# Pipelining the first block's normalisation and the last block's output rows by pairs of row tiles, with separate PSUM banks for the first block's projections

A Trainium2 kernel in raw Bass, reviewed for correctness before it was run.

## The reference

~~~python
import jax, jax.numpy as jnp
from jax import lax
import numpy as np
D_MODEL = 1024
BATCH = 1
SEQ = 2048
DEPTH = 1
CHUNK = 64
HEAD_DIM = 64
RMS_EPS = 1e-6
NEG_INF = -1e30
A_HEADS = 8
A_WIDTH = A_HEADS * HEAD_DIM
A_LEFT_CHUNKS = 8
A_BAND = (A_LEFT_CHUNKS + 1) * CHUNK
REL_CLIP = 256
REL_TABLE = 2 * REL_CLIP + 1
B_Q_HEADS = 8
B_KV_HEADS = 2
B_GROUP = B_Q_HEADS // B_KV_HEADS
B_WIDTH = B_Q_HEADS * HEAD_DIM
B_KV_WIDTH = B_KV_HEADS * HEAD_DIM
B_WINDOW = 128
B_WINDOW_CHUNKS = B_WINDOW // CHUNK
B_BAND = B_WINDOW_CHUNKS * CHUNK
N_BRANCHES = 2
IN_WIDTHS = (A_WIDTH, A_WIDTH, A_WIDTH, A_WIDTH,
             B_WIDTH, B_KV_WIDTH, B_KV_WIDTH, B_WIDTH,
             N_BRANCHES * D_MODEL)
IN_COLS = int(sum(IN_WIDTHS))
IN_SPLITS = [int(v) for v in np.cumsum(IN_WIDTHS)[:-1]]
ATTN_SCALE = HEAD_DIM ** -0.5
kernel_name = "hybrid_chunked_relbias_swa_sink_gated"
def rms_norm(x, g):
    xf = x.astype(jnp.float32)
    y = xf * lax.rsqrt(jnp.mean(xf * xf, axis=-1, keepdims=True) + RMS_EPS)
    return (y * g.astype(jnp.float32)).astype(x.dtype)
def chunk_band(t, n_left):
    b, s = t.shape[:2]
    nc = s // CHUNK
    tc = t.reshape((b, nc, CHUNK) + t.shape[2:])
    pad = [(0, 0), (n_left, 0)] + [(0, 0)] * (tc.ndim - 2)
    tp = jnp.pad(tc, pad)
    return jnp.concatenate([tp[:, j:j + nc] for j in range(n_left + 1)], axis=2)
def band_valid(nc, n_left):
    c = jnp.arange(nc)[:, None]
    j = jnp.arange(n_left + 1)[None, :]
    return jnp.repeat((c - n_left + j) >= 0, CHUNK, axis=1)
def alibi_slopes(n):
    start = 2.0 ** (-8.0 / n)
    return np.asarray([start ** (h + 1) for h in range(n)], dtype=np.float32)
def chunked_relbias_attention(q, k, v, rel_bias):
    b, s, h, d = q.shape
    nc = s // CHUNK
    qc = q.reshape(b, nc, CHUNK, h, d)
    kb = chunk_band(k, A_LEFT_CHUNKS)
    vb = chunk_band(v, A_LEFT_CHUNKS)
    scores = jnp.einsum('bnqhd,bnkhd->bhnqk', qc, kb,
                        preferred_element_type=jnp.float32) * ATTN_SCALE
    dist = np.arange(CHUNK)[:, None] + A_LEFT_CHUNKS * CHUNK - np.arange(A_BAND)[None, :]
    idx = np.clip(dist, -REL_CLIP, REL_CLIP) + REL_CLIP
    bias = rel_bias.astype(jnp.float32)[:, idx]
    scores = scores + bias[:, None]
    valid = band_valid(nc, A_LEFT_CHUNKS)
    scores = jnp.where(valid[None, None, :, None, :], scores, NEG_INF)
    p = jax.nn.softmax(scores, axis=-1)
    out = jnp.einsum('bhnqk,bnkhd->bnqhd', p.astype(v.dtype), vb)
    return out.reshape(b, s, h * d)
def sliding_window_gqa_sinks(q, k, v, sinks):
    b, s, hq, d = q.shape
    nc = s // CHUNK
    qc = q.reshape(b, nc, CHUNK, B_KV_HEADS, B_GROUP, d)
    kb = chunk_band(k, B_WINDOW_CHUNKS - 1)
    vb = chunk_band(v, B_WINDOW_CHUNKS - 1)
    scores = jnp.einsum('bnqkgd,bnskd->bkgnqs', qc, kb,
                        preferred_element_type=jnp.float32) * ATTN_SCALE
    slopes = jnp.asarray(alibi_slopes(B_Q_HEADS)).reshape(B_KV_HEADS, B_GROUP)
    dist = np.abs(np.arange(CHUNK)[:, None] + (B_WINDOW_CHUNKS - 1) * CHUNK
                  - np.arange(B_BAND)[None, :]).astype(np.float32)
    scores = scores - slopes[:, :, None, None, None] * jnp.asarray(dist)
    valid = band_valid(nc, B_WINDOW_CHUNKS - 1)
    scores = jnp.where(valid[None, None, None, :, None, :], scores, NEG_INF)
    sink = sinks.astype(jnp.float32).reshape(B_KV_HEADS, B_GROUP)[None, :, :, None, None, None]
    m = jnp.maximum(jnp.max(scores, axis=-1, keepdims=True), sink)
    e = jnp.exp(scores - m)
    p = e / (jnp.sum(e, axis=-1, keepdims=True) + jnp.exp(sink - m))
    out = jnp.einsum('bkgnqs,bnskd->bnqkgd', p.astype(v.dtype), vb)
    return out.reshape(b, s, hq * d)
def hybrid_layer(x, g_pre, w_in, rel_bias, sinks, w_branch_a, w_branch_b, w_out, g_post):
    b, s, _ = x.shape
    h = rms_norm(x, g_pre)
    proj = h @ w_in
    qa, ka, va, za, qb, kb, vb, zb, gl = jnp.split(proj, IN_SPLITS, axis=-1)
    ya = chunked_relbias_attention(qa.reshape(b, s, A_HEADS, HEAD_DIM),
                                   ka.reshape(b, s, A_HEADS, HEAD_DIM),
                                   va.reshape(b, s, A_HEADS, HEAD_DIM), rel_bias)
    ya = ya * jax.nn.silu(za)
    yb = sliding_window_gqa_sinks(qb.reshape(b, s, B_Q_HEADS, HEAD_DIM),
                                  kb.reshape(b, s, B_KV_HEADS, HEAD_DIM),
                                  vb.reshape(b, s, B_KV_HEADS, HEAD_DIM), sinks)
    yb = yb * jax.nn.silu(zb)
    gates = jax.nn.sigmoid(gl.astype(jnp.float32)).astype(x.dtype).reshape(b, s, N_BRANCHES, D_MODEL)
    merged = gates[:, :, 0] * (ya @ w_branch_a) + gates[:, :, 1] * (yb @ w_branch_b)
    out = merged @ w_out
    return x + rms_norm(out, g_post)
def setup_inputs(seed: int = 0) -> dict:
    key = jax.random.key(seed)
    ks = jax.random.split(key, 10)
    f32 = jnp.float32
    x = jax.random.normal(ks[0], (BATCH, SEQ, D_MODEL), f32)
    g_pre = 1.0 + 0.05 * jax.random.normal(ks[1], (DEPTH, D_MODEL), f32)
    w_in = jax.random.normal(ks[2], (DEPTH, D_MODEL, IN_COLS), f32) * D_MODEL ** -0.5
    rel_bias = 0.1 * jax.random.normal(ks[3], (DEPTH, A_HEADS, REL_TABLE), f32)
    sinks = 0.5 * jax.random.normal(ks[4], (DEPTH, B_Q_HEADS), f32)
    w_branch_a = jax.random.normal(ks[5], (DEPTH, A_WIDTH, D_MODEL), f32) * A_WIDTH ** -0.5
    w_branch_b = jax.random.normal(ks[6], (DEPTH, B_WIDTH, D_MODEL), f32) * B_WIDTH ** -0.5
    w_out = jax.random.normal(ks[7], (DEPTH, D_MODEL, D_MODEL), f32) * D_MODEL ** -0.5
    g_post = 1.0 + 0.05 * jax.random.normal(ks[8], (DEPTH, D_MODEL), f32)
    return {"x": x, "g_pre": g_pre, "w_in": w_in, "rel_bias": rel_bias, "sinks": sinks,
            "w_branch_a": w_branch_a, "w_branch_b": w_branch_b, "w_out": w_out,
            "g_post": g_post}
def reference(x, g_pre, w_in, rel_bias, sinks, w_branch_a, w_branch_b, w_out, g_post):
    for l in range(DEPTH):
        x = hybrid_layer(x, g_pre[l], w_in[l], rel_bias[l], sinks[l],
                         w_branch_a[l], w_branch_b[l], w_out[l], g_post[l])
    return x
_drawn_inputs = setup_inputs
def setup_inputs(seed=0):
    import zlib
    import numpy as np
    out = dict(_drawn_inputs(seed))
    spreads = {}
    factors = {'rel_bias': 2.778, 'sinks': 4.803}
    for name, (base, spread) in spreads.items():
        noise = np.random.default_rng([zlib.crc32(name.encode()), seed]).standard_normal(out[name].shape)
        drawn = base * np.exp(spread * noise) if base else spread * noise
        out[name] = __import__('jax').numpy.asarray(drawn.astype(out[name].dtype))
    for name, factor in factors.items():
        out[name] = (out[name] * factor).astype(out[name].dtype)
    return out
~~~

## The kernel before

This version passed the check below.

Parts that the change does not touch are left out, as marked.

~~~python
from contextlib import ExitStack
import concourse.bass as bass
from concourse import mybir
F32 = mybir.dt.float32
F32R = mybir.dt.float32r
ALU = mybir.AluOpType
ACT = mybir.ActivationFunctionType
AX = mybir.AxisListType
P = 128
D = 1024
KT = D // P
HD = 64
CHUNK = 64
NH = 8
HP = NH // 2
BLK = 512
TT = BLK // P
A_TILES = 5
A_KEYS = A_TILES * P
B_KEYS = 3 * CHUNK
REL = 513
REL_ROW = A_KEYS + P
REL_NEAR = REL_ROW - (A_KEYS - 1 - REL // 2)
EPS = 1e-6
MASKED = -1e30
FAR = 1e33
C_QA, C_KA, C_VA, C_ZA, C_QB, C_KB, C_VB, C_ZB, C_G = 0, 512, 1024, 1536, 2048, 2560, 2688, 2816, 3328
U_VA, U_VB, U_KB, U_KA, U_QA, U_QB, U_ZA, U_ZB, U_G, U_M, U_O, UNITS = 0, 4, 5, 6, 10, 14, 18, 22, 26, 42, 50, 58
T_GROUPS = (C_KA, C_QA, C_QB, C_ZA, C_ZB)
STEPS = TT * HP
BANK_VA = (0, 1, 2, 3)
BANK_KB, BANK_VB = 4, 5
BANK_T = (7, 6)
BANK_H = (4, 5, 6, 7) * 2
BANK_PT = (4, 5)
BANK_Y, BANK_G = 6, 7
def slot_fill(u):
    order = [(U_VA, 0, 1), (U_VA + 2, 1, 1), (U_VB, 0, 1)]
    for u0 in range(U_KA, UNITS, 4):
        n = 3 if U_M <= u0 < U_O else 2 if U_QB <= u0 < U_ZA or U_ZB <= u0 < U_G else 1
        order += [(u0, 0, n), (u0 + 2, 1, n)]
    count = [0, 0]
    for first, slot, n in order:
        count[slot] += n
        if first <= u < first + 2:
            return slot, count[slot]
    return count
FILLS = slot_fill(UNITS)
def build_block(nc, x, g_pre, w_in, rel_bias, sinks, w_branch_a, w_branch_b, w_out, g_post, out):
    S = x.shape[1]
    NB = S // BLK
# ... lines 52 to 57 left out
    rel_rows = nc.dram_tensor("rel_rows", (NH, P, REL_ROW), F32, kind="Internal").ap()
    with ExitStack() as ctx:
        def sb(name, shape, dt=F32):
            return ctx.enter_context(nc.sbuf_tensor(name, shape, dt))
        def sem(name):
            return ctx.enter_context(nc.semaphore(name))
# ... lines 64 to 106 left out
        ps = ctx.enter_context(nc.psum_tensor("ps", [P, 8, 512], F32))
# ... lines 108 to 195 left out
        def _(sp):
# ... lines 197 to 218 left out
            def store_rows(b):
                for t in range(TT):
                    sp.wait_ge(added, b * TT + t + 1)
                    sp.dma_start(out_v[b][:, t, :], out_rows[:, t, :]).then_inc(stored, 16)
            def body(b, first, last):
                pair(0, w_rows(w_in_v, 0, C_VA), b, None if first else -2)
                pair(1, w_rows(w_in_v, 4, C_VA), b, None if first else 0)
                pair(0, w_cols(slice(C_KB, C_KB + 256)), b, U_VA + 2)
                sp.wait_ge(hi_ready, b * UNITS + U_VB + 1)
                sp.wait_ge(lo_ready, b * UNITS + U_VB + 1)
                sp.dma_start(raw_cols(0, 1), w_in_v[:, :, C_KA:C_KA + P]).then_inc(ka_full, 16)
                if first:
                    sp.wait_ge(ready["relrow"], 2)
                    sp.dma_start(rel_rows, gates[0:NH, 0:2, :].rearrange("h a n -> h (a n)")[:, 0:REL_ROW]
                                 .unsqueeze(1).broadcast_to([NH, P, REL_ROW])).then_inc(ready["relst"], 16)
                else:
                    store_rows(b - 1)
                sp.wait_ge(hi_ready, b * UNITS + U_KB + 1)
                sp.wait_ge(lo_ready, b * UNITS + U_KB + 1)
                sp.dma_start(raw_cols(0, 0), w_in_v[:, :, C_KA + P:C_KA + 2 * P]).then_inc(raw_full[0], 16)
                for n, c in enumerate(T_GROUPS):
                    if first and n == 1:
                        sp.wait_ge(ready["relst"], 16)
                        sp.dma_start(bias_a[:, :, :], bass.AP(
                            tensor=rel_rows.tensor, offset=P - 1,
                            ap=[[REL_ROW - 1, P], [P * REL_ROW, NH], [1, A_KEYS]])).then_inc(ready["bias"], 16)
                    u0 = U_KA + 4 * n
                    halves = [w_heads(c, 0), w_heads(c, 2)] if c in (C_QB, C_ZB) else \
# ... lines 247 to 257 left out
                for u0 in range(U_M, U_O, 4):
# ... lines 259 to 261 left out
                    if u0 == U_M and not last:
                        sp.wait_ge(yT_hi, b * KT + KT)
                        sp.wait_ge(yT_lo, b * KT + KT)
                        for t in range(TT):
                            sp.dma_start(x_rows[:, t, :], x_v[b + 1][:, t, :]).then_inc(x_full[t], 16)
                for u0 in range(U_O, UNITS, 4):
                    for slot in range(2):
                        if u0 + 2 * slot == UNITS - 2:
# ... lines 270 to 274 left out
                            for t in range(TT):
                                sp.dma_start(x_rows[:, t, :], x_v[b][:, t, :]).then_inc(res_full, 16)
                        pair(slot, w_rows(w_out_v, 4 * slot, 128 * (u0 - U_O)), b, u0 + 2 * slot - 2)
            for t in range(TT):
                sp.dma_start(x_rows[:, t, :], x_v[0][:, t, :]).then_inc(x_full[t], 16)
            sp.dma_start(pa[0:NH, 0, 0, 0:REL], rel_bias[0]).then_inc(ready["rel"], 16)
            with nc.allow_non_contiguous_dma(reason="1024 words, once"):
                sp.dma_start(gpre[:, :], g_pre[0].rearrange("(k p) -> p k", p=P)).then_inc(ready["dma"], 16)
            sp.dma_start(sink[:, :, :].rearrange("p j i -> p (j i)"), sinks[0:1, :].broadcast_to([P, NH])).then_inc(ready["dma"], 16)
            sp.dma_start(gpost[:, :], g_post[0:1, :].broadcast_to([P, D])).then_inc(ready["dma"], 16)
            body(0, True, False)
            with sp.Fori(1, NB - 1) as b:
                body(b, False, False)
            body(NB - 1, False, True)
            store_rows(NB - 1)
            sp.wait_ge(stored, NB * TT * 16)
        @block.gpsimd
        def _(pool):
            def guess(sem, count):
                pool.wait_ge(sem, count)
                pool.tensor_tensor(r0[:, :], var[:, :], mhalf[:, :], ALU.pow).then_inc(pow_done, 1)
            def body(b, first, last):
                if not last:
                    guess(var_x, b + 2)
                guess(var_o, b + 1)
            pool.memset(mhalf[:, :], -0.5).then_inc(ready["mhalf"], 1)
            pool.memset(ident[:, :], 0.0).then_inc(ready["ident0"], 1)
            pool.wait_ge(ready["ident0"], 1)
            pool.affine_select(out=ident[:, :], in_=ident[:, :], compare_op=ALU.not_equal, fill=1.0, base=0,
                               pattern=[[-1, P]], channel_multiplier=1).then_inc(ready["ident"], 1)
            pool.iota(dist_b[:, :], pattern=[[-1, B_KEYS]], base=CHUNK, channel_multiplier=1,
                      allow_small_or_imprecise_dtypes=True).then_inc(ready["dist0"], 1)
            guess(var_x, 1)
            pool.wait_ge(ready["bias"], 16)
            pool.wait_ge(ready["dist1"], 1)
            for n, (place, value) in enumerate([(bias_a[0:HD, :, A_KEYS - CHUNK:A_KEYS], MASKED),
                                                (bias_a[HD:P, :, 0:CHUNK], MASKED),
                                                (dist_b[0:HD, 2 * CHUNK:B_KEYS], FAR),
                                                (dist_b[HD:P, 0:CHUNK], FAR)]):
                if n:
                    pool.wait_ge(ready["mask"], n)
                pool.memset(place, value).then_inc(ready["mask"], 1)
            pool.wait_ge(ready["mask"], 4)
            body(0, True, False)
            with pool.Fori(1, NB - 1) as b:
                body(b, False, False)
            body(NB - 1, False, True)
        @block.scalar
        def _(act):
            def split_hi(b, u, first):
# ... lines 325 to 327 left out
                else:
                    act.wait_ge(raw_full[slot], b * (16 * FILLS[slot]) + fill * 16)
                if not (first and u < 2):
                    act.wait_ge(unit_done, b * UNITS + (u - 1))
                act.activation(part_unit(w_hi, u), raw_unit(u), ACT.Copy).then_inc(hi_ready, 1)
            def x_square(b, t, outs):
                act.wait_ge(x_full[t], b * 16 + 16)
                if outs is not None:
                    act.wait_ge(out_sq, outs)
                if t:
                    act.wait_ge(sq_done, b * TT + t)
                act.activation(squares, x_rows[:, t, :].rearrange("p (a n) -> p a n", a=2), ACT.Square,
                               accum_out=ssx[:, t:t + 1])\
                   .then_inc(sq_done, 1)
            def h_high(b, k):
                for k in range(k, k + HP):
                    act.wait_ge(turned, b * KT + k + 1)
                    act.activation(act_hi[:, k, :], ps[:, BANK_H[k], :], ACT.Copy, scale=gpre[:, k:k + 1])\
                       .then_inc(hT_hi, 1)
            def k_high(dst, src):
                for j in range(2):
                    act.activation(dst(j)[0:HD], src[HD * j:HD * j + HD, :], ACT.Copy).then_inc(k_hi, 1)
            def body(b, first, last):
                def q_high(t, hp):
# ... lines 352 to 354 left out
                    for j in range(2):
                        for half in range(2):
                            act.activation(q_parts[HD * half:HD * half + HD, 0, j, :, :],
                                           q[HD * j:HD * j + HD, hp::HP, t * P:t * P + P], ACT.Copy).then_inc(q_hi, 1)
                def exps(t, hp):
                    s = b * STEPS + t * HP + hp
# ... lines 361 to 374 left out
                def step(i):
# ... lines 376 to 378 left out
                    for j in range(2):
                        act.wait_ge(turn[j], s + 1)
                        act.activation(pa[:, hp % 2, j, 0:m], ps[:, BANK_PT[j], 0:m], ACT.Copy).then_inc(pt_ready[j], 1)
                    if i < STEPS:
                        exps(*divmod(i, HP))
                    if i + 1 < STEPS:
                        q_high(*divmod(i + 1, HP))
                    if i == STEPS:
                        act.wait_ge(yt_read, b * (2 * TT) + 2 * TT - 1)
                        for k in range(HP):
                            act.activation(y_a[:, k, :], zx[:, k, :], ACT.Copy).then_inc(yT_hi, 1)
                    act.wait_ge(unit_done, b * UNITS + (U_G + i))
                    if i == STEPS:
                        act.wait_ge(yt_read, b * (2 * TT) + 2 * TT)
                        for k in range(HP, KT):
                            act.activation(act_hi[:, k, :], zx[:, k, :], ACT.Copy).then_inc(yT_hi, 1)
                        split_hi(b, U_M + 1, first)
                    act.activation(gates[:, i - 1, :], ps[:, BANK_G, :], ACT.Tanh, scale=0.5).then_inc(gate_read, 1)
                    if i < STEPS:
                        split_hi(b, U_G + i + 1, first)
                for u in range(U_G):
                    if U_ZA <= u < U_G:
                        act.wait_ge(unit_done, b * UNITS + u + 1)
                        act.activation(zx[:, u - U_ZA, :], ps[:, BANK_T[u % 2], :], ACT.Tanh, scale=0.5)\
                           .then_inc(tanh_done, 1)
                    if u == U_KB:
                        if not first:
                            act.wait_ge(shifted, b * 7)
                        act.wait_ge(unit_done, b * UNITS + u + 1)
                        k_high(lambda j: k_b[:, j, HD:HD + BLK], ps[:, BANK_KB, :])
                    if U_KA <= u < U_QA:
                        act.wait_ge(unit_done, b * UNITS + u + 1)
                        k_high(lambda j: k_a[:, 2 * (u - U_KA) + j, BLK:2 * BLK], ps[:, BANK_T[u % 2], :])
                    if u == U_ZA + 2:
                        act.wait_ge(proj_read, b * 26 + U_ZA)
                        q_high(0, 0)
                    split_hi(b, u + 2, first)
# ... lines 416 to 420 left out
                for c in range(KT):
                    split_hi(b, U_M + c + 2, first)
                    act.wait_ge(m_sum, b * KT + c + 1)
                    act.activation(hi_r[:, c, :], pa[:, c % 2, 0, 0:BLK], ACT.Copy).then_inc(m_hi, 1)
                    if c < 2 and not last:
                        for h in range(HP * c, HP * c + HP, 2):
                            act.activation(k_a[:, h:h + 2, 0:BLK], k_a[:, h:h + 2, BLK:2 * BLK], ACT.Copy)\
                               .then_inc(shifted, 1)
                    if c == 6 and not last:
                        act.activation(v_a[:, 0:TT, :], v_a[:, TT:2 * TT, :], ACT.Copy).then_inc(shifted, 1)
                    if c == 7 and not last:
                        act.activation(k_b[:, :, 0:HD], k_b[:, :, BLK:BLK + HD], ACT.Copy).then_inc(shifted, 1)
                        act.activation(v_bh[:, 0, :], v_bh[:, TT, :], ACT.Copy).then_inc(shifted, 1)
                    if 2 <= c < 6 and not last:
                        x_square(b + 1, c - 2, None if first or c > 2 else b * (2 * TT))
# ... lines 436 to 448 left out
                for t in range(TT):
                    square(b, last, t, 1)
            def square(b, last, t, half):
                n = half * TT + t
                if t < TT - 1:
# ... lines 454 to 456 left out
                if n >= 2:
                    act.wait_ge(out_sq, b * (2 * TT) + (n - 1))
                else:
                    act.wait_ge(sq_done, b * TT + (TT if last else 2 * TT))
                act.activation(squares[:, n % 2, :], ps[:, half * TT + t, :], ACT.Square,
                               accum_out=ssq[:, half, t:t + 1]).then_inc(out_sq, 1)
            for t in range(TT):
                x_square(0, t, None)
            split_hi(0, 0, True)
            split_hi(0, 1, True)
            act.wait_ge(ready["dma"], 48)
            h_high(0, 0)
            h_high(0, HP)
            body(0, True, False)
            with act.Fori(1, NB - 1) as b:
                body(b, False, False)
            body(NB - 1, False, True)
        @block.vector
        def _(dve):
            def split_lo(b, u):
                dve.wait_ge(hi_ready, b * UNITS + (u + 1))
                dve.tensor_tensor(part_unit(w_lo, u), raw_unit(u), as_f32(part_unit(w_hi, u)), ALU.subtract)\
                   .then_inc(lo_ready, 1)
            def refine(n):
                dve.wait_ge(pow_done, n + 1)
                dve.tensor_tensor(r1[:, :], r0[:, :], r0[:, :], ALU.mult).then_inc(newton, 1)
                dve.wait_ge(newton, n * 4 + 1)
                dve.tensor_tensor(r1[:, :], r1[:, :], var[:, :], ALU.mult).then_inc(newton, 1)
                dve.wait_ge(newton, n * 4 + 2)
                dve.tensor_scalar(r1[:, :], r1[:, :], -0.5, 1.5, ALU.mult, ALU.add).then_inc(newton, 1)
                dve.wait_ge(newton, n * 4 + 3)
                dve.tensor_tensor(rstd[:, :], r1[:, :], r0[:, :], ALU.mult).then_inc(newton, 1)
                dve.wait_ge(newton, n * 4 + 4)
            def x_var(b):
                dve.wait_ge(sq_done, b * TT + TT)
                dve.tensor_scalar(var[:, :], ssx[:, :], 1.0 / D, EPS, ALU.mult, ALU.add).then_inc(var_x, 1)
            def x_norm(t):
                dve.tensor_scalar(x_rows[:, t, :], x_rows[:, t, :], rstd[:, t:t + 1], None, ALU.mult)\
                   .then_inc(h_ready, 1)
            def h_low(b, k):
                for k in range(k, k + HP):
                    dve.wait_ge(hT_hi, b * KT + k + 1)
                    dve.scalar_tensor_tensor(out=act_lo[:, k, :], in0=ps[:, BANK_H[k], :], scalar=gpre[:, k:k + 1],
                                             in1=as_f32(act_hi[:, k, :]), op0=ALU.mult, op1=ALU.subtract)\
                       .then_inc(hT_lo, 1)
            def add_rows(b, t):
                if t == 0:
                    dve.wait_ge(weighed, b * (2 * TT) + 2 * TT)
                    dve.wait_ge(res_full, b * (16 * TT) + 16 * TT)
                dve.scalar_tensor_tensor(out=out_rows[:, t, :], in0=out_rows[:, t, :], scalar=rstd[:, t:t + 1],
                                         in1=x_rows[:, t, :], op0=ALU.mult, op1=ALU.add).then_inc(added, 1)
            def body(b, first, last):
                def scores_of(t, hp):
                    s = b * STEPS + t * HP + hp
                    par = hp % 2
                    n = t + 1 if first else A_TILES
                    b0 = CHUNK if first and t == 0 else 0
                    dve.wait_ge(qk_done, s + 1)
                    for j in range(2):
# ... lines 516 to 522 left out
                    for j in range(2):
                        dve.tensor_tensor_reduce(pa[:, par, j, 0:n * P], scores[j][:, P:P + n * P],
                                                 bias_a[:, 2 * hp + j, A_KEYS - n * P:A_KEYS], 1.0, -3e38,
                                                 ALU.add, ALU.max, rmax[:, j:j + 1]).then_inc(scores_read, 1)
                    dve.wait_ge(scores_read, s * 2 + 2)
                    dve.tensor_scalar(nmax[:, 0:2], rmax[:, 0:2], -1.0, None, ALU.mult).then_inc(nmax_a, 1)
                    dve.wait_ge(biased_b, s * 2 + 2)
                    dve.tensor_reduce(rmax[:, 2:4], b_thirds(par)[:, 0:3:2, :] if b0 else pb[:, par, :, :],
                                      AX.X, ALU.max).then_inc(max_b, 1)
                    dve.wait_ge(max_b, s + 1)
                    dve.scalar_tensor_tensor(out=nmax[:, 2:4], in0=rmax[:, 2:4], scalar=-1.0, in1=nsink[:, :, hp],
                                             op0=ALU.mult, op1=ALU.min).then_inc(nmax_b, 1)
                    dve.wait_ge(nmax_b, s + 1)
                    dve.tensor_tensor(esink[:, :], sink[:, :, hp], nmax[:, 2:4], ALU.add).then_inc(sink_arg, 1)
                def values_of(t, hp):
                    s = b * STEPS + t * HP + hp
# ... lines 539 to 559 left out
                def q_low(t, hp):
                    s = b * STEPS + t * HP + hp
                    dve.wait_ge(q_hi, s * 4 + 4)
                    for j in range(2):
                        rows_j = slice(HD * j, HD * j + HD)
                        dve.tensor_tensor(q_parts[0:HD, 1, j, :, :], q[rows_j, hp::HP, t * P:t * P + P],
                                          as_f32(q_parts[rows_j, 0, j, :, :]), ALU.subtract).then_inc(q_lo, 1)
                def k_low(n, dst, src):
                    dve.wait_ge(k_hi, b * (2 * TT + 2) + 2 * n + 2)
                    for j in range(2):
# ... lines 570 to 572 left out
                def inverse_of(t, hp):
                    s = b * STEPS + t * HP + hp
                    par = hp % 2
                    dve.wait_ge(exp_sink, s + 1)
                    dve.tensor_tensor(rsum[:, par, 2:4], rsum[:, par, 2:4], esink[:, :], ALU.add).then_inc(sum_b, 1)
                    dve.wait_ge(sum_b, s + 1)
                    dve.reciprocal(rinv[:, :], rsum[:, par, :]).then_inc(inv_ready, 1)
                def gate_y(t):
                    for br in range(2):
                        z_t = zx[:, br * HP:br * HP + HP, t * P:t * P + P]
                        dve.wait_ge(yt_done, b * (2 * TT) + (t * 2 + br + 1))
                        dve.tensor_tensor(z_t, ps[:, BANK_PT[br], :].rearrange("p (k n) -> p k n", k=HP), z_t, ALU.mult)\
                           .then_inc(yt_read, 1)
                for u in range(U_G):
                    if u >= U_VB:
                        dve.wait_ge(unit_done, b * UNITS + u + 1)
                    bank = ps[:, BANK_T[u % 2], :]
                    if u == U_VB:
                        dve.tensor_copy(pa[:, 0, 0, 0:BLK], ps[:, BANK_VB, :]).then_inc(v_staged, 1)
                    elif u == U_KB:
                        k_low(0, lambda j: k_b[:, j, HD:HD + BLK], ps[:, BANK_KB, :]).then_inc(proj_read, 1)
                    elif U_KA <= u < U_QA:
                        k_low(1 + u - U_KA, lambda j: k_a[:, 2 * (u - U_KA) + j, BLK:2 * BLK], bank).then_inc(proj_read, 1)
                    elif U_QA <= u < U_ZA:
                        if not first and u == U_QA:
                            dve.wait_ge(stored, b * (16 * TT))
                        dve.tensor_scalar(q[:, u - U_QA, :], bank, HD ** -0.5, None, ALU.mult).then_inc(proj_read, 1)
                    elif u >= U_ZA:
                        n = u - U_ZA
                        dve.wait_ge(tanh_done, b * KT + n + 1)
                        dve.scalar_tensor_tensor(out=zx[:, n, :], in0=zx[:, n, :], scalar=1.0, in1=bank,
                                                 op0=ALU.add, op1=ALU.mult).then_inc(proj_read, 1)
                    split_lo(b, u + 2)
                    if u < TT and not first:
                        if u == 0:
                            refine(2 * b)
                        add_rows(b - 1, u)
                    if u == U_ZA + 2:
                        q_low(0, 0)
                    if u == U_KB:
                        dve.wait_ge(v_turned, b + 1)
                        if not first:
                            dve.wait_ge(shifted, b * 7)
                        v_rows = ps[:, BANK_VB, :].rearrange("p (t c) -> p t c", t=TT)
                        for j in range(2):
                            dve.tensor_copy(v_bh[HD * j:HD * j + HD, 1:TT + 1, :],
                                            v_rows[HD:P, :, HD * j:HD * j + HD])
                        dve.tensor_copy(v_b[:, :, :], v_rows).then_inc(proj_read, 1)
                    if u == U_G - 2:
                        if first:
                            dve.wait_ge(ready["mask"], 4)
                        scores_of(0, 0)
                        q_low(0, 1)
                    if u == U_VA + 3:
                        dve.wait_ge(unit_done, b * UNITS + u + 1)
                        if not first:
                            dve.wait_ge(shifted, b * 7)
                        for t in range(TT):
                            dve.tensor_copy(v_a[:, TT + t, :], ps[:, BANK_VA[t], :]).then_inc(proj_read, 1)
                for i in range(1, STEPS + 1):
                    t, hp = divmod(i - 1, HP)
                    inverse_of(t, hp)
                    if i < STEPS:
                        scores_of(*divmod(i, HP))
                    values_of(t, hp)
# ... lines 638 to 647 left out
                for c in range(KT):
# ... lines 649 to 652 left out
                    dve.scalar_tensor_tensor(out=b_side, in0=gates[:, KT + c, :], scalar=1.0,
                                             in1=ps[:, 2 * (c % 2) + 1, :], op0=ALU.add, op1=ALU.mult)\
                       .then_inc(merge_read, 1)
                    split_lo(b, U_M + c + 2)
                    dve.wait_ge(merge_read, b * KT + c + 1)
                    dve.tensor_tensor(m, m, b_side, ALU.add).then_inc(m_sum, 1)
                    dve.wait_ge(m_hi, b * KT + c + 1)
                    dve.tensor_tensor(lo_r[:, c, :], m, as_f32(hi_r[:, c, :]), ALU.subtract).then_inc(m_lo, 1)
                    if c == 5 and not last:
                        x_var(b + 1)
                    if c == 6 and not last:
                        refine(2 * b + 1)
                        x_norm(0)
                    if c == 7 and not last:
                        x_norm(1)
                def weigh(t, half):
                    dve.wait_ge(out_sq, b * (2 * TT) + (half * TT + t + 1))
                    dve.tensor_tensor(out_rows[:, t, half * 512:half * 512 + 512], ps[:, half * TT + t, :],
                                      gpost[:, half * 512:half * 512 + 512], ALU.mult).then_inc(weighed, 1)
                for u in range(U_O, UNITS):
                    if u + 2 < UNITS:
                        split_lo(b, u + 2)
                    elif not last:
                        split_lo(b + 1, u + 2 - UNITS)
                    if u == U_O and not last:
                        x_norm(2)
                        x_norm(3)
                        h_low(b + 1, 0)
                    if u == U_O + 1 and not last:
                        h_low(b + 1, HP)
                    if u == U_O + 3:
                        for t in range(TT):
                            weigh(t, 0)
                for t in range(TT):
                    weigh(t, 1)
                dve.tensor_tensor(ssq[:, 0, :], ssq[:, 0, :], ssq[:, 1, :], ALU.add).then_inc(sq_sum, 1)
                dve.wait_ge(sq_sum, b + 1)
                dve.tensor_scalar(var[:, :], ssq[:, 0, :], 1.0 / D, 16 * EPS, ALU.mult, ALU.add).then_inc(var_o, 1)
                if last:
                    refine(2 * b + 1)
                    for t in range(TT):
                        add_rows(b, t)
            x_var(0)
            refine(0)
            for t in range(TT):
                x_norm(t)
            split_lo(0, 0)
            split_lo(0, 1)
            dve.wait_ge(ready["dma"], 48)
            h_low(0, 0)
            h_low(0, HP)
            dve.tensor_scalar(nsink[:, :, :], sink[:, :, :], -1.0, None, ALU.mult).then_inc(ready["nsink"], 1)
            far = REL_ROW - REL_NEAR
            rel_row = gates[0:NH, 0:2, :].rearrange("p a n -> p (a n)")
            dve.wait_ge(ready["rel"], 16)
            dve.tensor_copy(rel_row[:, 0:far], pa[0:NH, 0, 0, REL - 1:REL].broadcast_to([NH, far])).then_inc(ready["relrow"], 1)
            dve.tensor_copy(rel_row[:, far:REL_ROW], pa[0:NH, 0, 0, REL - REL_NEAR:REL][:, ::-1]).then_inc(ready["relrow"], 1)
            dve.wait_ge(ready["dist0"], 1)
            dve.scalar_tensor_tensor(out=dist_b[:, :], in0=dist_b[:, :], scalar=-1.0, in1=dist_b[:, :],
                                     op0=ALU.mult, op1=ALU.max).then_inc(ready["dist1"], 1)
            body(0, True, False)
            with dve.Fori(1, NB - 1) as b:
# ... lines 715 to 717 left out
        def _(pe):
            def three(out_ap, lhs, rhs, start, stop):
                (lh, ll), (rh, rl) = lhs, rhs
                pe.matmul(out_ap, lh, rh, start=start, stop=False)
                pe.matmul(out_ap, lh, rl, start=False, stop=False)
                return pe.matmul(out_ap, ll, rh, start=False, stop=stop)
            def w_tile(slot, k):
                return cols(w_hi, slot)[:, k, :], cols(w_lo, slot)[:, k, :]
            def w_row(slot, k):
                return rows(w_hi, slot)[:, k, :], rows(w_lo, slot)[:, k, :]
            def a_cols(k):
                return act_hi[:, k, :], act_lo[:, k, :]
            def y_cols(k):
                if k < HP:
                    return y_a[:, k, :], y_a[:, HP + k, :]
                return a_cols(k)
            def a_tile(k, t):
                return act_hi[:, k, t * P:t * P + P], act_lo[:, k, t * P:t * P + P]
            def m_tile(k, t):
                return hi_r[:, k, t * P:t * P + P], lo_r[:, k, t * P:t * P + P]
            def turn_h(b, k):
                if k:
                    pe.wait_ge(hT_lo, b * KT + k)
                for t in range(TT):
                    if not k:
                        pe.wait_ge(h_ready, b * TT + t + 1)
                    for i in range(k, k + HP):
                        m = pe.transpose(ps[:, BANK_H[i], t * P:t * P + P], x_rows[:, t, i * P:i * P + P], ident[:, :])
                        if t == TT - 1:
                            m.then_inc(turned, 1)
            def body(b, first, last):
                if not first:
                    pe.wait_ge(weighed, b * (2 * TT) - TT)
                for u in range(U_VA, U_VB):
                    pe.wait_ge(lo_ready, b * UNITS + u + 1)
                    if first:
                        pe.wait_ge(hT_lo, 2 * u + 2)
                    for t in range(TT):
                        for i in range(2):
                            k = 2 * u + i
                            m = three(ps[:, BANK_VA[t], :], a_tile(k, t), w_row(u % 2, i), k == 0, k == KT - 1)
                    m.then_inc(unit_done, 1)
                if not first:
                    pe.wait_ge(weighed, b * (2 * TT))
                for u, bank in (U_VB, BANK_VB), (U_KB, BANK_KB):
                    pe.wait_ge(lo_ready, b * UNITS + u + 1)
                    for k in range(KT):
                        m = three(ps[:, bank, :], w_tile(u % 2, k), a_cols(k), k == 0, k == KT - 1)
                    m.then_inc(unit_done, 1)
                pe.wait_ge(v_staged, b + 1)
                for t in range(TT):
                    m = pe.transpose(ps[:, BANK_VB, t * P:t * P + P], pa[:, 0, 0, t * P:t * P + P], ident[:, :])
                m.then_inc(v_turned, 1)
                def column_unit(u, j):
                    pe.wait_ge(lo_ready, u + 1)
                    for k in range(KT):
                        m = three(ps[:, BANK_T[j], :], w_tile(j, k), a_cols(k), k == 0, k == KT - 1)
                    m.then_inc(unit_done, 1)
                for j in range(2):
                    column_unit(b * UNITS + (U_KA + j), j)
                with pe.Fori(1, (U_G - U_KA) // 2 - 1) as i:
                    for j in range(2):
                        pe.wait_ge(proj_read, b * 26 + i * 2 + (U_KA + j - 1))
                        column_unit(b * UNITS + i * 2 + (U_KA + j), j)
                def gate_part(hp, ks):
                    for k in ks:
                        m = three(ps[:, BANK_G, :], w_tile(hp % 2, k), a_cols(k), k == 0, k == KT - 1)
                    return m
                def scores_of(t, hp):
# ... lines 787 to 804 left out
                def step(i):
# ... lines 806 to 811 left out
                    def gate_wait():
                        pe.wait_ge(lo_ready, b * UNITS + (U_G + i))
                        if i == 1:
                            pe.wait_ge(proj_read, b * 26 + 25)
                        else:
                            pe.wait_ge(gate_read, s)
# ... lines 818 to 845 left out
                    else:
                        pe.wait_ge(proj_read, b * 26 + 26)
                    v0 = TT + t - (n - 1)
                    if n == A_TILES:
# ... lines 850 to 877 left out
                    if i == STEPS:
                        gate_part(hp, range(ks[3], ks[4])).then_inc(unit_done, 1)
                pe.wait_ge(proj_read, b * 26 + (U_G - 3))
                column_unit(b * UNITS + (U_G - 2), 0)
                scores_of(0, 0)
                pe.wait_ge(proj_read, b * 26 + (U_G - 2))
                column_unit(b * UNITS + (U_G - 1), 1)
                for i in range(1, STEPS + 1):
# ... lines 886 to 898 left out
                for u in range(U_O, UNITS):
# ... lines 900 to 903 left out
                    if u == U_O + 4 and not last:
                        pe.wait_ge(hT_lo, b * KT + 2 * KT)
                    for t in range(TT):
                        if u == U_O and t % 2 == 0:
                            pe.wait_ge(merge_read, b * KT + KT - 1 + t // 2)
                        for i in range(2):
                            k = 2 * i0 + i
                            m = three(ps[:, half * TT + t, :], m_tile(k, t), w_row(u % 2, i), k == 0, k == KT - 1)
                        if i0 == 3 and t < TT - 1:
                            m.then_inc(row_done, 1)
                    m.then_inc(unit_done, 1)
                    if u == U_O + 1 and not last:
                        pe.wait_ge(gate_read, b * STEPS + STEPS)
                        turn_h(b + 1, 0)
                    if u == U_O + 2 and not last:
                        turn_h(b + 1, HP)
            pe.wait_ge(ready["ident"], 1)
            turn_h(0, 0)
            turn_h(0, HP)
            body(0, True, False)
            with pe.Fori(1, NB - 1) as b:
                body(b, False, False)
            body(NB - 1, False, True)
_INS = ["x", "g_pre", "w_in", "rel_bias", "sinks", "w_branch_a", "w_branch_b", "w_out", "g_post"]
def kernel(**inputs):
# ... lines 929 to 934 left out
    for name in _INS:
        a = _np.ascontiguousarray(inputs[name])
        arrays[f"in_{name}"] = a
        args.append(nc.dram_tensor(f"in_{name}", a.shape, _mybir.dt.from_np(a.dtype), kind="ExternalInput").ap())
    shape = tuple(inputs["x"].shape)
    args.append(nc.dram_tensor("out_x", shape, F32, kind="ExternalOutput").ap())
# ... lines 941 to 944 left out
~~~

## The change

The change shortens the kernel's head and tail. In the prologue the row variances, Newton steps and scalings run on two row tiles at a time, and the transposed rows fill all eight PSUM banks, so that the second half need not wait for the first to be drained. Block 0 therefore puts its VA, KB and VB projections in other banks, so VA can start once the first four transposed banks are read. In the last block the weighing, variance and residual add also go by pairs, so the first two row tiles are stored sooner.

~~~diff
--- before.py
+++ after.py
@@ -27,12 +27,14 @@
 C_QA, C_KA, C_VA, C_ZA, C_QB, C_KB, C_VB, C_ZB, C_G = 0, 512, 1024, 1536, 2048, 2560, 2688, 2816, 3328
 U_VA, U_VB, U_KB, U_KA, U_QA, U_QB, U_ZA, U_ZB, U_G, U_M, U_O, UNITS = 0, 4, 5, 6, 10, 14, 18, 22, 26, 42, 50, 58
 T_GROUPS = (C_KA, C_QA, C_QB, C_ZA, C_ZB)
 STEPS = TT * HP
-BANK_VA = (0, 1, 2, 3)
-BANK_KB, BANK_VB = 4, 5
+ALL, PAIRS = slice(0, TT), (slice(0, 2), slice(2, TT))
+BANK_VA, BANK_KB, BANK_VB = (0, 1, 2, 3), 4, 5
+BANK_VA0, BANK_KB0, BANK_VB0 = (4, 5, 6, 7), 0, 1
 BANK_T = (7, 6)
 BANK_H = (4, 5, 6, 7) * 2
+BANK_H0 = (4, 5, 6, 7, 0, 1, 2, 3)
 BANK_PT = (4, 5)
 BANK_Y, BANK_G = 6, 7
 def slot_fill(u):
     order = [(U_VA, 0, 1), (U_VA + 2, 1, 1), (U_VB, 0, 1)]
@@ -289,23 +291,27 @@
             store_rows(NB - 1)
             sp.wait_ge(stored, NB * TT * 16)
         @block.gpsimd
         def _(pool):
-            def guess(sem, count):
+            def guess(sem, count, ts=ALL):
                 pool.wait_ge(sem, count)
-                pool.tensor_tensor(r0[:, :], var[:, :], mhalf[:, :], ALU.pow).then_inc(pow_done, 1)
+                pool.tensor_tensor(r0[:, ts], var[:, ts], mhalf[:, ts], ALU.pow).then_inc(pow_done, 1)
             def body(b, first, last):
                 if not last:
-                    guess(var_x, b + 2)
-                guess(var_o, b + 1)
+                    guess(var_x, b + 3)
+                    guess(var_o, b + 1)
+                else:
+                    for g, ts in enumerate(PAIRS):
+                        guess(var_o, b + 1 + g, ts)
             pool.memset(mhalf[:, :], -0.5).then_inc(ready["mhalf"], 1)
             pool.memset(ident[:, :], 0.0).then_inc(ready["ident0"], 1)
             pool.wait_ge(ready["ident0"], 1)
             pool.affine_select(out=ident[:, :], in_=ident[:, :], compare_op=ALU.not_equal, fill=1.0, base=0,
                                pattern=[[-1, P]], channel_multiplier=1).then_inc(ready["ident"], 1)
             pool.iota(dist_b[:, :], pattern=[[-1, B_KEYS]], base=CHUNK, channel_multiplier=1,
                       allow_small_or_imprecise_dtypes=True).then_inc(ready["dist0"], 1)
-            guess(var_x, 1)
+            for g, ts in enumerate(PAIRS):
+                guess(var_x, 1 + g, ts)
             pool.wait_ge(ready["bias"], 16)
             pool.wait_ge(ready["dist1"], 1)
             for n, (place, value) in enumerate([(bias_a[0:HD, :, A_KEYS - CHUNK:A_KEYS], MASKED),
                                                 (bias_a[HD:P, :, 0:CHUNK], MASKED),
@@ -338,12 +344,12 @@
                     act.wait_ge(sq_done, b * TT + t)
                 act.activation(squares, x_rows[:, t, :].rearrange("p (a n) -> p a n", a=2), ACT.Square,
                                accum_out=ssx[:, t:t + 1])\
                    .then_inc(sq_done, 1)
-            def h_high(b, k):
+            def h_high(b, k, banks=BANK_H):
                 for k in range(k, k + HP):
                     act.wait_ge(turned, b * KT + k + 1)
-                    act.activation(act_hi[:, k, :], ps[:, BANK_H[k], :], ACT.Copy, scale=gpre[:, k:k + 1])\
+                    act.activation(act_hi[:, k, :], ps[:, banks[k], :], ACT.Copy, scale=gpre[:, k:k + 1])\
                        .then_inc(hT_hi, 1)
             def k_high(dst, src):
                 for j in range(2):
                     act.activation(dst(j)[0:HD], src[HD * j:HD * j + HD, :], ACT.Copy).then_inc(k_hi, 1)
@@ -404,9 +410,9 @@
                     if u == U_KB:
                         if not first:
                             act.wait_ge(shifted, b * 7)
                         act.wait_ge(unit_done, b * UNITS + u + 1)
-                        k_high(lambda j: k_b[:, j, HD:HD + BLK], ps[:, BANK_KB, :])
+                        k_high(lambda j: k_b[:, j, HD:HD + BLK], ps[:, BANK_KB0 if first else BANK_KB, :])
                     if U_KA <= u < U_QA:
                         act.wait_ge(unit_done, b * UNITS + u + 1)
                         k_high(lambda j: k_a[:, 2 * (u - U_KA) + j, BLK:2 * BLK], ps[:, BANK_T[u % 2], :])
                     if u == U_ZA + 2:
@@ -464,10 +470,10 @@
                 x_square(0, t, None)
             split_hi(0, 0, True)
             split_hi(0, 1, True)
             act.wait_ge(ready["dma"], 48)
-            h_high(0, 0)
-            h_high(0, HP)
+            h_high(0, 0, BANK_H0)
+            h_high(0, HP, BANK_H0)
             body(0, True, False)
             with act.Fori(1, NB - 1) as b:
                 body(b, False, False)
             body(NB - 1, False, True)
@@ -476,33 +482,33 @@
             def split_lo(b, u):
                 dve.wait_ge(hi_ready, b * UNITS + (u + 1))
                 dve.tensor_tensor(part_unit(w_lo, u), raw_unit(u), as_f32(part_unit(w_hi, u)), ALU.subtract)\
                    .then_inc(lo_ready, 1)
-            def refine(n):
+            def refine(n, ts=ALL):
                 dve.wait_ge(pow_done, n + 1)
-                dve.tensor_tensor(r1[:, :], r0[:, :], r0[:, :], ALU.mult).then_inc(newton, 1)
+                dve.tensor_tensor(r1[:, ts], r0[:, ts], r0[:, ts], ALU.mult).then_inc(newton, 1)
                 dve.wait_ge(newton, n * 4 + 1)
-                dve.tensor_tensor(r1[:, :], r1[:, :], var[:, :], ALU.mult).then_inc(newton, 1)
+                dve.tensor_tensor(r1[:, ts], r1[:, ts], var[:, ts], ALU.mult).then_inc(newton, 1)
                 dve.wait_ge(newton, n * 4 + 2)
-                dve.tensor_scalar(r1[:, :], r1[:, :], -0.5, 1.5, ALU.mult, ALU.add).then_inc(newton, 1)
+                dve.tensor_scalar(r1[:, ts], r1[:, ts], -0.5, 1.5, ALU.mult, ALU.add).then_inc(newton, 1)
                 dve.wait_ge(newton, n * 4 + 3)
-                dve.tensor_tensor(rstd[:, :], r1[:, :], r0[:, :], ALU.mult).then_inc(newton, 1)
+                dve.tensor_tensor(rstd[:, ts], r1[:, ts], r0[:, ts], ALU.mult).then_inc(newton, 1)
                 dve.wait_ge(newton, n * 4 + 4)
-            def x_var(b):
-                dve.wait_ge(sq_done, b * TT + TT)
-                dve.tensor_scalar(var[:, :], ssx[:, :], 1.0 / D, EPS, ALU.mult, ALU.add).then_inc(var_x, 1)
+            def x_var(b, ts=ALL):
+                dve.wait_ge(sq_done, b * TT + ts.stop)
+                dve.tensor_scalar(var[:, ts], ssx[:, ts], 1.0 / D, EPS, ALU.mult, ALU.add).then_inc(var_x, 1)
             def x_norm(t):
                 dve.tensor_scalar(x_rows[:, t, :], x_rows[:, t, :], rstd[:, t:t + 1], None, ALU.mult)\
                    .then_inc(h_ready, 1)
-            def h_low(b, k):
+            def h_low(b, k, banks=BANK_H):
                 for k in range(k, k + HP):
                     dve.wait_ge(hT_hi, b * KT + k + 1)
-                    dve.scalar_tensor_tensor(out=act_lo[:, k, :], in0=ps[:, BANK_H[k], :], scalar=gpre[:, k:k + 1],
+                    dve.scalar_tensor_tensor(out=act_lo[:, k, :], in0=ps[:, banks[k], :], scalar=gpre[:, k:k + 1],
                                              in1=as_f32(act_hi[:, k, :]), op0=ALU.mult, op1=ALU.subtract)\
                        .then_inc(hT_lo, 1)
             def add_rows(b, t):
-                if t == 0:
-                    dve.wait_ge(weighed, b * (2 * TT) + 2 * TT)
+                if t % 2 == 0:
+                    dve.wait_ge(weighed, b * (2 * TT) + TT + t + 2)
                     dve.wait_ge(res_full, b * (16 * TT) + 16 * TT)
                 dve.scalar_tensor_tensor(out=out_rows[:, t, :], in0=out_rows[:, t, :], scalar=rstd[:, t:t + 1],
                                          in1=x_rows[:, t, :], op0=ALU.mult, op1=ALU.add).then_inc(added, 1)
             def body(b, first, last):
@@ -582,16 +588,17 @@
                         z_t = zx[:, br * HP:br * HP + HP, t * P:t * P + P]
                         dve.wait_ge(yt_done, b * (2 * TT) + (t * 2 + br + 1))
                         dve.tensor_tensor(z_t, ps[:, BANK_PT[br], :].rearrange("p (k n) -> p k n", k=HP), z_t, ALU.mult)\
                            .then_inc(yt_read, 1)
+                va, kb, vb = (BANK_VA0, BANK_KB0, BANK_VB0) if first else (BANK_VA, BANK_KB, BANK_VB)
                 for u in range(U_G):
                     if u >= U_VB:
                         dve.wait_ge(unit_done, b * UNITS + u + 1)
                     bank = ps[:, BANK_T[u % 2], :]
                     if u == U_VB:
-                        dve.tensor_copy(pa[:, 0, 0, 0:BLK], ps[:, BANK_VB, :]).then_inc(v_staged, 1)
+                        dve.tensor_copy(pa[:, 0, 0, 0:BLK], ps[:, vb, :]).then_inc(v_staged, 1)
                     elif u == U_KB:
-                        k_low(0, lambda j: k_b[:, j, HD:HD + BLK], ps[:, BANK_KB, :]).then_inc(proj_read, 1)
+                        k_low(0, lambda j: k_b[:, j, HD:HD + BLK], ps[:, kb, :]).then_inc(proj_read, 1)
                     elif U_KA <= u < U_QA:
                         k_low(1 + u - U_KA, lambda j: k_a[:, 2 * (u - U_KA) + j, BLK:2 * BLK], bank).then_inc(proj_read, 1)
                     elif U_QA <= u < U_ZA:
                         if not first and u == U_QA:
@@ -604,17 +611,17 @@
                                                  op0=ALU.add, op1=ALU.mult).then_inc(proj_read, 1)
                     split_lo(b, u + 2)
                     if u < TT and not first:
                         if u == 0:
-                            refine(2 * b)
+                            refine(2 * b + 1)
                         add_rows(b - 1, u)
                     if u == U_ZA + 2:
                         q_low(0, 0)
                     if u == U_KB:
                         dve.wait_ge(v_turned, b + 1)
                         if not first:
                             dve.wait_ge(shifted, b * 7)
-                        v_rows = ps[:, BANK_VB, :].rearrange("p (t c) -> p t c", t=TT)
+                        v_rows = ps[:, vb, :].rearrange("p (t c) -> p t c", t=TT)
                         for j in range(2):
                             dve.tensor_copy(v_bh[HD * j:HD * j + HD, 1:TT + 1, :],
                                             v_rows[HD:P, :, HD * j:HD * j + HD])
                         dve.tensor_copy(v_b[:, :, :], v_rows).then_inc(proj_read, 1)
@@ -627,9 +634,9 @@
                         dve.wait_ge(unit_done, b * UNITS + u + 1)
                         if not first:
                             dve.wait_ge(shifted, b * 7)
                         for t in range(TT):
-                            dve.tensor_copy(v_a[:, TT + t, :], ps[:, BANK_VA[t], :]).then_inc(proj_read, 1)
+                            dve.tensor_copy(v_a[:, TT + t, :], ps[:, va[t], :]).then_inc(proj_read, 1)
                 for i in range(1, STEPS + 1):
                     t, hp = divmod(i - 1, HP)
                     inverse_of(t, hp)
                     if i < STEPS:
@@ -660,9 +667,9 @@
                     dve.tensor_tensor(lo_r[:, c, :], m, as_f32(hi_r[:, c, :]), ALU.subtract).then_inc(m_lo, 1)
                     if c == 5 and not last:
                         x_var(b + 1)
                     if c == 6 and not last:
-                        refine(2 * b + 1)
+                        refine(2 * b + 2)
                         x_norm(0)
                     if c == 7 and not last:
                         x_norm(1)
                 def weigh(t, half):
@@ -682,26 +689,34 @@
                         h_low(b + 1, HP)
                     if u == U_O + 3:
                         for t in range(TT):
                             weigh(t, 0)
-                for t in range(TT):
-                    weigh(t, 1)
-                dve.tensor_tensor(ssq[:, 0, :], ssq[:, 0, :], ssq[:, 1, :], ALU.add).then_inc(sq_sum, 1)
-                dve.wait_ge(sq_sum, b + 1)
-                dve.tensor_scalar(var[:, :], ssq[:, 0, :], 1.0 / D, 16 * EPS, ALU.mult, ALU.add).then_inc(var_o, 1)
-                if last:
-                    refine(2 * b + 1)
+                def row_var(n, ts):
+                    dve.tensor_tensor(ssq[:, 0, ts], ssq[:, 0, ts], ssq[:, 1, ts], ALU.add).then_inc(sq_sum, 1)
+                    dve.wait_ge(sq_sum, n + 1)
+                    dve.tensor_scalar(var[:, ts], ssq[:, 0, ts], 1.0 / D, 16 * EPS, ALU.mult, ALU.add).then_inc(var_o, 1)
+                if not last:
                     for t in range(TT):
-                        add_rows(b, t)
-            x_var(0)
-            refine(0)
-            for t in range(TT):
-                x_norm(t)
+                        weigh(t, 1)
+                    row_var(b, ALL)
+                else:
+                    for g, ts in enumerate(PAIRS):
+                        for t in range(ts.start, ts.stop):
+                            weigh(t, 1)
+                        row_var(b + g, ts)
+                        refine(2 * b + 2 + g, ts)
+                        for t in range(ts.start, ts.stop):
+                            add_rows(b, t)
+            for g, ts in enumerate(PAIRS):
+                x_var(0, ts)
+                refine(g, ts)
+                for t in range(ts.start, ts.stop):
+                    x_norm(t)
             split_lo(0, 0)
+            dve.wait_ge(ready["dma"], 48)
+            h_low(0, 0, BANK_H0)
             split_lo(0, 1)
-            dve.wait_ge(ready["dma"], 48)
-            h_low(0, 0)
-            h_low(0, HP)
+            h_low(0, HP, BANK_H0)
             dve.tensor_scalar(nsink[:, :, :], sink[:, :, :], -1.0, None, ALU.mult).then_inc(ready["nsink"], 1)
             far = REL_ROW - REL_NEAR
             rel_row = gates[0:NH, 0:2, :].rearrange("p a n -> p (a n)")
             dve.wait_ge(ready["rel"], 16)
@@ -734,46 +749,49 @@
             def a_tile(k, t):
                 return act_hi[:, k, t * P:t * P + P], act_lo[:, k, t * P:t * P + P]
             def m_tile(k, t):
                 return hi_r[:, k, t * P:t * P + P], lo_r[:, k, t * P:t * P + P]
-            def turn_h(b, k):
-                if k:
+            def turn_h(b, k, banks=BANK_H):
+                if k and banks == BANK_H:
                     pe.wait_ge(hT_lo, b * KT + k)
                 for t in range(TT):
                     if not k:
                         pe.wait_ge(h_ready, b * TT + t + 1)
                     for i in range(k, k + HP):
-                        m = pe.transpose(ps[:, BANK_H[i], t * P:t * P + P], x_rows[:, t, i * P:i * P + P], ident[:, :])
+                        m = pe.transpose(ps[:, banks[i], t * P:t * P + P], x_rows[:, t, i * P:i * P + P], ident[:, :])
                         if t == TT - 1:
                             m.then_inc(turned, 1)
             def body(b, first, last):
+                va, kb, vb = (BANK_VA0, BANK_KB0, BANK_VB0) if first else (BANK_VA, BANK_KB, BANK_VB)
                 if not first:
                     pe.wait_ge(weighed, b * (2 * TT) - TT)
                 for u in range(U_VA, U_VB):
                     pe.wait_ge(lo_ready, b * UNITS + u + 1)
                     if first:
-                        pe.wait_ge(hT_lo, 2 * u + 2)
+                        pe.wait_ge(hT_lo, max(HP, 2 * u + 2))
                     for t in range(TT):
                         for i in range(2):
                             k = 2 * u + i
-                            m = three(ps[:, BANK_VA[t], :], a_tile(k, t), w_row(u % 2, i), k == 0, k == KT - 1)
+                            m = three(ps[:, va[t], :], a_tile(k, t), w_row(u % 2, i), k == 0, k == KT - 1)
                     m.then_inc(unit_done, 1)
                 if not first:
                     pe.wait_ge(weighed, b * (2 * TT))
-                for u, bank in (U_VB, BANK_VB), (U_KB, BANK_KB):
+                for u, bank in (U_VB, vb), (U_KB, kb):
                     pe.wait_ge(lo_ready, b * UNITS + u + 1)
                     for k in range(KT):
                         m = three(ps[:, bank, :], w_tile(u % 2, k), a_cols(k), k == 0, k == KT - 1)
                     m.then_inc(unit_done, 1)
                 pe.wait_ge(v_staged, b + 1)
                 for t in range(TT):
-                    m = pe.transpose(ps[:, BANK_VB, t * P:t * P + P], pa[:, 0, 0, t * P:t * P + P], ident[:, :])
+                    m = pe.transpose(ps[:, vb, t * P:t * P + P], pa[:, 0, 0, t * P:t * P + P], ident[:, :])
                 m.then_inc(v_turned, 1)
                 def column_unit(u, j):
                     pe.wait_ge(lo_ready, u + 1)
                     for k in range(KT):
                         m = three(ps[:, BANK_T[j], :], w_tile(j, k), a_cols(k), k == 0, k == KT - 1)
                     m.then_inc(unit_done, 1)
+                if first:
+                    pe.wait_ge(proj_read, TT)
                 for j in range(2):
                     column_unit(b * UNITS + (U_KA + j), j)
                 with pe.Fori(1, (U_G - U_KA) // 2 - 1) as i:
                     for j in range(2):
@@ -917,10 +935,10 @@
                         turn_h(b + 1, 0)
                     if u == U_O + 2 and not last:
                         turn_h(b + 1, HP)
             pe.wait_ge(ready["ident"], 1)
-            turn_h(0, 0)
-            turn_h(0, HP)
+            turn_h(0, 0, BANK_H0)
+            turn_h(0, HP, BANK_H0)
             body(0, True, False)
             with pe.Fori(1, NB - 1) as b:
                 body(b, False, False)
             body(NB - 1, False, True)
~~~

## The check

The check is the build for the chip, then a run in the instruction-level simulator with its race detector on. The run must end, and the outputs must be finite and agree with the reference within bounds. The ways it can end:

A. it passes
B. a data race: two accesses to the same memory (SBUF, PSUM or DRAM) that nothing orders, a PSUM bank conflict among them
C. a semaphore race: a wait that different increments can meet, or an increment or clear that is not ordered with a wait and can change what the wait sees
D. deadlock or hang: instructions wait on each other for ever, whether the build finds the cycle, the simulator stops, or the run times out
E. NaN or inf turns up in an output or on the way
F. wrong values: finite, but they differ from the reference by more than the check allows
G. a read of memory that was never written or still holds another tile's data, or an access out of bounds
H. the build refuses the kernel: no space, an operand or instruction that the hardware rules do not allow, or a check of the builder such as low-precision accumulation
I. the chip stops the program with an error

## The review, before the run

**PSUM banks in block 0 (most risk)**
- `turn_h(0, 0, BANK_H0)` fills banks 4–7. `turn_h(0, HP, BANK_H0)` fills banks 0–3 with no `hT_lo` wait. Nothing used 0–3 earlier, so skipping the wait is sound.
- VA now accumulates in banks 4–7. `pe.wait_ge(hT_lo, max(HP, 2 * u + 2))` gives 4, 4, 6, 8. At 4, DVE has read banks 4–7, and so has ACT, since `h_low` waits on `hT_hi`. The values also cover operands k = 2u and 2u+1. A plain `2u+2` would have let unit 0 write banks 6 and 7 under their readers.
- While VA writes 4–7, ACT and DVE read only 0–3. The Trainium skill's PSUM page makes bank × quadrant the unit of collision, and these banks differ.
- VB goes to bank 1 and KB to bank 0, both after `hT_lo` ≥ 8, so the transposed halves are drained. The transposes back into bank 1 wait on `v_staged`.
- The first column units write banks 7 and 6, where VA tiles 3 and 2 sit. The new `pe.wait_ge(proj_read, TT)` covers this: the first four `proj_read` increments are the four `v_a` copies.
- Scores presumably use banks 0–3. `scores_of(0, 0)` follows `proj_read` ≥ 23. KB's DVE read is increment 5 and VB's last copy is 6. ACT's KB read precedes `k_low` through `k_hi`. The `v_bh` copies come before increment 6 on DVE.
- Banks 4–5 serve as `BANK_PT` only in the steps, later still.
- Each VA bank holds one accumulation group, with `start` only at k = 0, and PE writes nothing else into 4–7 between units.

**Reciprocal-root counts, NB = 4**
- `var_x`: the prologue gives 1 and 2, and block b gives b+3. Pool waits 1, 2, then `b + 3`.
- `pow_done`: prologue 1 and 2, then block b gives 2b+3 (x) and 2b+4 (out). `refine(2 * b + 2)` waits 2b+3. The next block's `refine(2 * b + 1)` waits 2b+2, the previous block's out.
- Last block, b = 3: out of block 2 is 8, and the pairs give 9 and 10. `refine(2 * b + 2 + g, ts)` waits 9 and 10.
- `newton`: n runs 0, 1, 2, … with no gap and four increments each, so the `n * 4 + …` waits hold.
- `sq_sum` and `var_o` reach 4 and 5 through `row_var(b + g, ts)`. Pool waits `b + 1 + g`, which is 4 and 5.

**Small shared buffers**
- `x_var(0, ts)` waits `sq_done` ≥ 2, then 4. Of `ssx` and `x_rows`, ACT then writes only columns and reads only tiles of the other pair.
- Pool's second guess follows a `var_x` that DVE raises after its first refine, so `r0` and `var` are ordered.
- In the tail, ACT may write `ssq[:, 1, 2:4]` while DVE sums columns 0–1. The bytes are disjoint.

**Tail**
- `add_rows` waits `weighed` ≥ 8b+6 at t = 0 and 8b+8 at t = 2. Four half-0 weighs plus two or four half-1 weighs match exactly, in both the deferred and the last-block use.
- `res_full` cannot deadlock: SP issues the residual load before the last weight pair, and every half-1 weigh depends on that pair.
- ACT's squares and PE's last units do not wait on the tail work DVE now does between weighs.
- `store_rows(NB - 1)` waits on `added` row by row, with unchanged counts.

**Prologue order**
- `split_lo(0, 1)` now follows `h_low(0, 0)`. ACT issues both `split_hi` before `h_high`, so no cycle forms, and `lo_ready` still counts units in order.

**Numerics and build**
- The arithmetic is unchanged, only sliced to two columns at element-aligned offsets. No shape rule is newly touched.

The least trusted place is block 0's reuse of banks 0, 1, 6 and 7, because part of the scores code is left out. The visible waits close it.

Chances: A 89%, B 4%, C 1%, D 2%, E 1%, F 1%, G 1%, H 1%, I 0%.

Forecast: A

## The result

The version passed the check.

## Which parts matter

Each of these was run through the same check:

- the change without its part at lines 616 to 703 (from `v_rows = ps[:, BANK_VB, :].rearrange("p (t c) -> p t c", t=TT)`) of the kernel before: read memory that it had not written, or went out of bounds ("RuntimeError: Attempt to read data for sbuf tensor r0 (id: 39) accessed memory that's partially uninitialized")

## Why

The version passed. One run with a part left out shows that Pool's split guesses need DVE's split reads. The other orderings rest on counting lines.

**Row pairs in the prologue (shown by a run).** Pool's `for g, ts in enumerate(PAIRS): guess(var_x, 1 + g, ts)` writes two columns of `r0` per trip. DVE's matching loop runs `x_var(0, ts)` and then `refine(g, ts)`, which reads only those columns. Trip 0 raises `var_x` to 1, Pool raises `pow_done` to 1, and `refine` waits for 1. Trip 1 does the same with 2.

With lines 616 to 703 left unchanged, DVE keeps `x_var(0)` and `refine(0)` over all four columns. `pow_done` reaches 1 when Pool has written columns 0 and 1 only, yet DVE reads `r0[:, 0:4]`. That matches the tool's message about `r0`. The semaphore wait is met in that run, but one increment now stands for half the data.

**Count offsets.** The prologue now adds two to `pow_done` instead of one. Block b then brings it to 2b+3 (x) and 2b+4 (out). `refine(2 * b + 2)` waits for 2b+3, and the next block's `refine(2 * b + 1)` waits for the previous out. With four blocks, the last block's pairs give 9 and 10, which `refine(2 * b + 2 + g, ts)` awaits. An old index left in place would be met one guess too early. That slip was not run alone.

**Banks 4 to 7 in block 0.** VA now writes the banks that held the first transposed half. `pe.wait_ge(hT_lo, max(HP, 2 * u + 2))` gives 4, 4, 6, 8. At 4, `h_low` has read all four banks, and each of its reads waited on `hT_hi`, so ACT is finished as well. A bare `2 * u + 2` would let unit 0 start at 2 and write banks 6 and 7 under their readers (not run).

**Banks 0 to 3.** In the prologue `banks` differs from `BANK_H`, so `turn_h` skips its `hT_lo` wait before the second half. That half goes to banks no visible code has used before. VB and KB enter banks 1 and 0 after VA's last unit waited for `hT_lo` 8.

**Banks 7 and 6 after VA.** The column units follow `pe.wait_ge(proj_read, TT)`, and the first four increments are the four `v_a` copies. On DVE the `v_staged` copy comes after those copies, and PE waits on `v_staged` before this point. Whether the new wait is needed or only states the order directly was not run.

**Tail.** In the last block, `add_rows` waits for `weighed` at 8b+6 for t = 0 and 8b+8 for t = 2. Four half-0 weighs and then two or four half-1 weighs give exactly these. `row_var(b + g, ts)` raises `sq_sum` and `var_o` to 4 and 5, matching Pool's `b + 1 + g`.

**Not settled.** The left-out part also held DVE's `va` copies, its `v_rows` read of `vb`, `refine(2 * b + 2)`, DVE's split tail and the `BANK_H0` arguments of `h_low`; the `refine(2 * b + 1)` of the next block and the waits in `add_rows` were kept. The run stopped at `r0`, so it says nothing about those singly. The banks of the score matmuls stand in lines left out above. Nothing shown measures the speed gained.

## On a chip

Chip timing for block 0's new overlap is left open: PE writes banks 4–7 while ACT and DVE still drain 0–3. By the Trainium skill's PSUM page, accesses in different banks do not collide, while two engines in one bank and quadrant at once can give wrong data and end the run with an error status. That the banks stay apart rests on the code; no chip run is shown.

## The review in hindsight

The forecast was right. Two steps decided it: the table 4, 4, 6, 8 for `max(HP, 2 * u + 2)`, with its remark on what a plain `2u+2` would have done, and the renumbering of `pow_done` through 8, 9 and 10 in the last block.

One gap is real. The review counted `var_x` and `pow_done`, but under "Small shared buffers" it argued, for `r0` and `var`, only the order. It did not say that the columns Pool has written at each count are the columns `refine` reads. The run with a part left out fails on exactly that, with the count met. `guess(var_x, 1 + g, ts)` set beside `refine(g, ts)` shows the match directly.

It was right that `pe.wait_ge(proj_read, TT)` covers banks 6 and 7; it could have added that `pe.wait_ge(v_staged, b + 1)` stands earlier on PE, on a count that DVE raises after the same copies. That does not alter the verdict.

## What to carry to other kernels

When an operation is split into pieces, check for each semaphore value which columns have been written by then, and compare them with the columns the consumer reads. A count that is met can still stand for half the data, as the run with the unsplit consumer showed. When a prologue gains an increment, recount every later wait on that semaphore through the last loop trip. When a PSUM bank gets a new user, find the last access on each engine, read or write, and the wait of the new user that its completion meets, by bank and quadrant as the Trainium skill's PSUM page asks.
